# Sliding-window attention loop regrouped by block with the two head halves interleaved on the tensor engine, double-buffered probability tiles, and the gate-weight preload moved

A Trainium2 kernel in raw Bass for eight cores, reviewed for correctness before it was run.

## The reference

~~~python
import jax, jax.numpy as jnp
from jax import lax
import numpy as np
D_MODEL = 2048
BATCH = 8
SEQ = 2048
DEPTH = 1
N_META = 16
D_RNN = D_MODEL
N_RNN_BLOCKS = 8
RNN_BLOCK = D_RNN // N_RNN_BLOCKS
CONV_WIDTH = 4
LRU_C = 8.0
LRU_MIN_RAD = 0.9
LRU_MAX_RAD = 0.999
HEAD_DIM = 64
N_Q_HEADS = D_MODEL // HEAD_DIM
N_KV_HEADS = N_Q_HEADS // 8
GROUP = N_Q_HEADS // N_KV_HEADS
D_ATTN = N_Q_HEADS * HEAD_DIM
D_KV = N_KV_HEADS * HEAD_DIM
WINDOW = 128
BLOCK = 128
ROPE_THETA = 10000.0
NEG_INF = -1e30
N_BRANCHES = 2
LN_EPS = 1e-5
DEEPNORM_ALPHA = (2.0 * DEPTH) ** 0.25
DEEPNORM_BETA = (8.0 * DEPTH) ** -0.25
OFF_GR = D_RNN
OFF_Q = 2 * D_RNN
OFF_K = OFF_Q + D_ATTN
OFF_V = OFF_K + D_KV
OFF_GA = OFF_V + D_KV
OFF_G = OFF_GA + D_ATTN
D_IN = OFF_G + N_BRANCHES * D_MODEL
kernel_name = "hybrid_rglru_swa_sink_gated_merge"
def layer_norm(x, g, b):
    xf = x.astype(jnp.float32)
    mu = xf.mean(-1, keepdims=True)
    var = jnp.square(xf - mu).mean(-1, keepdims=True)
    y = (xf - mu) * lax.rsqrt(var + LN_EPS)
    return (y * g.astype(jnp.float32) + b.astype(jnp.float32)).astype(x.dtype)
def rope(x, pos):
    half = HEAD_DIM // 2
    inv = ROPE_THETA ** (-jnp.arange(half, dtype=jnp.float32) / half)
    ang = pos.astype(jnp.float32)[:, None] * inv[None, :]
    cos = jnp.cos(ang)[None, :, None, :]
    sin = jnp.sin(ang)[None, :, None, :]
    xf = x.astype(jnp.float32)
    x1, x2 = xf[..., :half], xf[..., half:]
    return jnp.concatenate([x1 * cos - x2 * sin, x2 * cos + x1 * sin], axis=-1).astype(x.dtype)
def causal_depthwise_conv(x, w, b):
    T = x.shape[1]
    xp = jnp.pad(x, ((0, 0), (CONV_WIDTH - 1, 0), (0, 0)))
    y = b
    for k in range(CONV_WIDTH):
        s = CONV_WIDTH - 1 - k
        y = y + w[k] * xp[:, s:s + T]
    return y
def rg_lru(x, w_ra, b_ra, w_ri, b_ri, lam):
    B, T, _ = x.shape
    xb = x.reshape(B, T, N_RNN_BLOCKS, RNN_BLOCK)
    gate_r = jax.nn.sigmoid((jnp.einsum('btnc,ncd->btnd', xb, w_ra).reshape(B, T, D_RNN) + b_ra).astype(jnp.float32))
    gate_i = jax.nn.sigmoid((jnp.einsum('btnc,ncd->btnd', xb, w_ri).reshape(B, T, D_RNN) + b_ri).astype(jnp.float32))
    log_a = LRU_C * gate_r * jax.nn.log_sigmoid(lam.astype(jnp.float32))
    a = jnp.exp(log_a)
    mult = jnp.sqrt(-jnp.expm1(2.0 * log_a))
    mult = jnp.where((jnp.arange(T) == 0)[None, :, None], 1.0, mult)
    u = mult * gate_i * x.astype(jnp.float32)
    def combine(left, right):
        a1, b1 = left
        a2, b2 = right
        return a1 * a2, a2 * b1 + b2
    _, h = lax.associative_scan(combine, (a, u), axis=1)
    return h.astype(x.dtype)
def sliding_window_sink_attention(q, k, v, sinks):
    B, T = q.shape[:2]
    pad = BLOCK - N_META
    Lp = T + pad
    NB = Lp // BLOCK
    padf = lambda t: jnp.pad(t, ((0, 0), (pad, 0), (0, 0), (0, 0)))
    qb = padf(q).reshape(B, NB, BLOCK, N_KV_HEADS, GROUP, HEAD_DIM)
    kb = padf(k).reshape(B, NB, BLOCK, N_KV_HEADS, HEAD_DIM)
    vb = padf(v).reshape(B, NB, BLOCK, N_KV_HEADS, HEAD_DIM)
    def banded(t):
        prev = jnp.pad(t, ((0, 0), (1, 0), (0, 0), (0, 0), (0, 0)))[:, :NB]
        meta = jnp.broadcast_to(t[:, :1, pad:], (B, NB, N_META, N_KV_HEADS, HEAD_DIM))
        return jnp.concatenate([meta, prev, t], axis=2)
    kk, vv = banded(kb), banded(vb)
    qi = jnp.arange(NB)[:, None] * BLOCK + jnp.arange(BLOCK)[None, :]
    jb = (jnp.arange(NB)[:, None] - 1) * BLOCK + jnp.arange(2 * BLOCK)[None, :]
    jm = pad + jnp.arange(N_META)
    band_ok = ((jb[:, None, :] >= BLOCK) & (jb[:, None, :] <= qi[:, :, None])
               & (qi[:, :, None] - jb[:, None, :] < WINDOW))
    meta_ok = jnp.broadcast_to(jm[None, None, :] <= qi[:, :, None], (NB, BLOCK, N_META))
    mask = jnp.concatenate([meta_ok, band_ok], axis=-1)
    s = jnp.einsum('bnqkgd,bnskd->bnkgqs', qb, kk).astype(jnp.float32) * (HEAD_DIM ** -0.5)
    s = jnp.where(mask[None, :, None, None], s, NEG_INF)
    sink = sinks.astype(jnp.float32).reshape(N_KV_HEADS, GROUP)[None, None, :, :, None, None]
    m = jnp.maximum(s.max(-1, keepdims=True), sink)
    p = jnp.exp(s - m)
    denom = p.sum(-1, keepdims=True) + jnp.exp(sink - m)
    o = jnp.einsum('bnkgqs,bnskd->bnqkgd', (p / denom).astype(v.dtype), vv)
    return o.reshape(B, Lp, D_ATTN)[:, pad:]
def hybrid_layer(h, pos, w_in, b_in, conv_w, conv_b, w_ra, b_ra, w_ri, b_ri, lam, sinks,
                 w_rnn_out, w_attn_out, w_o, b_o, ln_g, ln_b):
    B, T, _ = h.shape
    z = h @ w_in + b_in
    xr, gr, q, k, v, ga, mg = jnp.split(z, [OFF_GR, OFF_Q, OFF_K, OFF_V, OFF_GA, OFF_G], axis=-1)
    hr = rg_lru(causal_depthwise_conv(xr, conv_w, conv_b), w_ra, b_ra, w_ri, b_ri, lam)
    y_a = (hr * jax.nn.silu(gr)) @ w_rnn_out
    q = rope(q.reshape(B, T, N_Q_HEADS, HEAD_DIM), pos)
    k = rope(k.reshape(B, T, N_KV_HEADS, HEAD_DIM), pos)
    v = v.reshape(B, T, N_KV_HEADS, HEAD_DIM)
    o = sliding_window_sink_attention(q, k, v, sinks)
    y_b = (o * jax.nn.silu(ga)) @ w_attn_out
    g = jax.nn.sigmoid(mg.astype(jnp.float32)).astype(h.dtype)
    mixed = g[..., :D_MODEL] * y_a + g[..., D_MODEL:] * y_b
    out = mixed @ w_o + b_o
    return layer_norm(DEEPNORM_ALPHA * h + out, ln_g, ln_b)
def setup_inputs(seed: int = 0) -> dict:
    key = jax.random.key(seed)
    ks = jax.random.split(key, 24)
    f32 = jnp.float32
    nrm = lambda k, shape, scale: jax.random.normal(k, shape, f32) * scale
    u = jax.random.uniform(ks[12], (DEPTH, D_RNN), f32, LRU_MIN_RAD, LRU_MAX_RAD)
    s_rad = u ** (1.0 / LRU_C)
    lru_lambda = jnp.log(s_rad) - jnp.log1p(-s_rad)
    return {
        "x": jax.random.normal(ks[0], (BATCH, SEQ, D_MODEL), f32),
        "meta_tokens": nrm(ks[1], (N_META, D_MODEL), 1.0),
        "ln_emb_g": 1.0 + nrm(ks[2], (D_MODEL,), 0.01),
        "ln_emb_b": nrm(ks[3], (D_MODEL,), 0.01),
        "w_in": nrm(ks[4], (DEPTH, D_MODEL, D_IN), D_MODEL ** -0.5),
        "b_in": nrm(ks[5], (DEPTH, D_IN), 0.01),
        "conv_w": nrm(ks[6], (DEPTH, CONV_WIDTH, D_RNN), CONV_WIDTH ** -0.5),
        "conv_b": nrm(ks[7], (DEPTH, D_RNN), 0.01),
        "w_ra": nrm(ks[8], (DEPTH, N_RNN_BLOCKS, RNN_BLOCK, RNN_BLOCK), RNN_BLOCK ** -0.5),
        "b_ra": nrm(ks[9], (DEPTH, D_RNN), 0.01),
        "w_ri": nrm(ks[10], (DEPTH, N_RNN_BLOCKS, RNN_BLOCK, RNN_BLOCK), RNN_BLOCK ** -0.5),
        "b_ri": nrm(ks[11], (DEPTH, D_RNN), 0.01),
        "lru_lambda": lru_lambda,
        "sinks": nrm(ks[13], (DEPTH, N_Q_HEADS), 0.5),
        "w_rnn_out": nrm(ks[14], (DEPTH, D_RNN, D_MODEL), D_RNN ** -0.5 * DEEPNORM_BETA),
        "w_attn_out": nrm(ks[15], (DEPTH, D_ATTN, D_MODEL), D_ATTN ** -0.5 * DEEPNORM_BETA),
        "w_o": nrm(ks[16], (DEPTH, D_MODEL, D_MODEL), D_MODEL ** -0.5 * DEEPNORM_BETA),
        "b_o": nrm(ks[17], (DEPTH, D_MODEL), 0.01),
        "ln_g": 1.0 + nrm(ks[18], (DEPTH, D_MODEL), 0.01),
        "ln_b": nrm(ks[19], (DEPTH, D_MODEL), 0.01),
    }
def reference(x, meta_tokens, ln_emb_g, ln_emb_b, w_in, b_in, conv_w, conv_b, w_ra, b_ra, w_ri, b_ri,
              lru_lambda, sinks, w_rnn_out, w_attn_out, w_o, b_o, ln_g, ln_b):
    B = x.shape[0]
    meta = jnp.broadcast_to(meta_tokens.astype(x.dtype)[None], (B, N_META, D_MODEL))
    h = jnp.concatenate([meta, x], axis=1)
    h = layer_norm(h, ln_emb_g, ln_emb_b)
    pos = jnp.arange(h.shape[1])
    for l in range(DEPTH):
        h = hybrid_layer(h, pos, w_in[l], b_in[l], conv_w[l], conv_b[l], w_ra[l], b_ra[l], w_ri[l], b_ri[l],
                         lru_lambda[l], sinks[l], w_rnn_out[l], w_attn_out[l], w_o[l], b_o[l], ln_g[l], ln_b[l])
    return h[:, N_META:]
~~~

## The kernel before

This version passed the check below.

Parts that the change does not touch are left out, as marked.

~~~python
import contextlib
import numpy as np
import ml_dtypes
import concourse.bass as bass
import concourse.mybir as mybir
from concourse.bass_utils import run_bass_kernel_spmd
F32 = mybir.dt.float32
BF16 = mybir.dt.bfloat16
AF = mybir.ActivationFunctionType
ALU = mybir.AluOpType
D = 2048
SEQ = 2048
NMETA = 16
NT = 1024
OFF_GR, OFF_Q, OFF_K, OFF_V, OFF_GA, OFF_G = 2048, 4096, 6144, 6400, 6656, 8704
D_IN = 12800
LN_EPS = 1e-5
ALPHA = 2.0 ** 0.25
ENGS = ("pe", "act", "dve", "pool", "sp")
DEBUG = False
class Prog:
    def __init__(self, nc):
# ... lines 23 to 39 left out
    def _emit_waits(self, eng, waits):
        for s, v in waits.items():
            self.seen[eng][s] = v
            self.q[eng].append(("wait", s, v))
    def _deps(self, eng, reads, writes):
        waits = {}
# ... lines 46 to 52 left out
    def _commit(self, tok, reads, writes):
        for k in reads:
            self.readers.setdefault(k, []).append(tok)
        for k in writes:
            self.lastw[k] = tok
            self.readers[k] = []
    def op(self, eng, fn, reads=(), writes=(), signal=True):
        reads = tuple(reads)
        writes = tuple(writes)
# ... lines 62 to 69 left out
    def dma(self, queue, sem, fn, reads=(), writes=()):
# ... lines 71 to 81 left out
        self.q[queue].append(("op", fn, sem, 16))
    def barrier(self):
        for e in ENGS:
            waits = {}
# ... lines 86 to 91 left out
    def emit(self):
        nc = self.nc
        with contextlib.ExitStack() as st:
            sems = {}
            for s in sorted(self.sem_names):
                sems[s] = st.enter_context(nc.semaphore("sem_" + s))
# ... lines 98 to 145 left out
def build_program():
    nc = bass.Bass("TRN2", target_bir_lowering=False)
    P = Prog(nc)
    def din(name, shape, dt=F32):
        return nc.dram_tensor(name, list(shape), dt, kind="ExternalInput").ap()
# ... lines 151 to 180 left out
    out_d = nc.dram_tensor("out", [SEQ, D], F32, kind="ExternalOutput").ap()
    dbg = {}
    if DEBUG:
        for nm, shp, dt in (("dbg_hT", [2, 128, 16, NMETA + NT], BF16), ("dbg_AT", [2, 128, 16, NT], BF16), ("dbg_OG", [2, 128, 16, NT], BF16),
                            ("dbg_MX", [2, 128, 16, NT], BF16), ("dbg_out", [2, 128, 8, D], F32), ("dbg_KT", [2, 128, 4, NMETA + 128 + NT], BF16),
                            ("dbg_Vt", [2, 128, 9, 4, 64], BF16)):
            dbg[nm] = nc.dram_tensor(nm, shp, dt, kind="ExternalOutput").ap()
# ... lines 188 to 192 left out
    with st:
        def sb(name, shape, dt):
            return st.enter_context(nc.sbuf_tensor("s_" + name, list(shape), dt))
        def psb(name):
            return st.enter_context(nc.psum_tensor("ps_" + name, [128, 512], F32))
# ... lines 198 to 233 left out
        RH_W = 8320
        RAO_W = 16384
        RW_W = 16384
# ... lines 237 to 239 left out
        RH = Region(rh_t[:], RH_W)
        RAO = Region(rao_t[:], RAO_W)
        RW = Region(rw_t[:], RW_W)
        Zb = [psb(f"zb{i}") for i in range(3)]
        Sb = [psb(f"sbk{i}") for i in range(3)]
        OB = psb("ob")
        DB = psb("db")
# ... lines 247 to 253 left out
        sctr = [0]
        def next_s():
            i = sctr[0] % 3
            sctr[0] += 1
# ... lines 258 to 268 left out
        def late_setup():
            ld(rotm[:], rm_d, "rotm")
            ld(mask_c[:], mc_d, "mask_c")
            ld(mask_p[:], mp_d, "mask_p")
            ld(bin_c[:], bin_d, "bin_c")
            ld(bk_c[:], bk_d, "bk_c")
# ... lines 275 to 279 left out
            ld(bv_bc[:], bv_d, "bv_bc")
            P.op("dve", lambda e: e.memset(ones[:], 1.0), writes=["ones"])
            P.op("dve", lambda e: e.memset(one_t[:], 1.0), writes=["one_t"])
            P.op("dve", lambda e: e.memset(halo[:], 0.0), writes=["halo"])
            P.op("dve", lambda e: e.memset(hlast[:], 0.0), writes=["hlast"])
            P.op("dve", lambda e: e.memset(vm[:], 0.0), writes=["vm"])
            P.op("dve", lambda e: e.tensor_scalar(out=hbin_c[:], in0=bin_c[:], scalar1=0.5, scalar2=None, op0=ALU.mult), reads=["bin_c"], writes=["hbin_c"])
            P.op("dve", lambda e: e.tensor_scalar(out=hbra[:], in0=hbra[:], scalar1=0.5, scalar2=None, op0=ALU.mult), reads=["hbra"], writes=["hbra"])
            P.op("dve", lambda e: e.tensor_scalar(out=hbri[:], in0=hbri[:], scalar1=0.5, scalar2=None, op0=ALU.mult), reads=["hbri"], writes=["hbri"])
            P.op("act", lambda e: e.activation(out=cl[:], in_=lam[:], func=AF.Exp, scale=-1.0), reads=["lam"], writes=["cl"])
            P.op("dve", lambda e: e.tensor_scalar(out=cl[:], in0=cl[:], scalar1=1.0, scalar2=None, op0=ALU.add), reads=["cl"], writes=["cl"])
            P.op("act", lambda e: e.activation(out=cl[:], in_=cl[:], func=AF.Ln), reads=["cl"], writes=["cl"])
            P.op("dve", lambda e: e.tensor_scalar(out=hcl[:], in0=cl[:], scalar1=-4.0, scalar2=None, op0=ALU.mult), reads=["cl"], writes=["hcl"])
            P.op("dve", lambda e: e.tensor_scalar(out=cl[:], in0=cl[:], scalar1=-8.0, scalar2=None, op0=ALU.mult), reads=["cl", "hcl"], writes=["cl"])
        hT = RH.take((16, NMETA + NT), BF16)
        AT = RAO.take((16, NT), BF16)
        OG = RAO.take((16, NT), BF16)
        KT = RW.take((4, NMETA + 128 + NT), BF16)
        Vt = RW.take((9, 4, 64), BF16)
        RW_MARK = RW.off
        wctr = [0]
# ... lines 301 to 311 left out
        def preload(load_fn):
            i = wctr[0] % 3
            wctr[0] += 1
            load_fn(wz[i], f"wz{i}")
            preq.append((wz[i], f"wz{i}"))
        def load_wg(nb):
            wgi = wg[nb % 2]
            wgk = f"wg{nb % 2}"
            P.dma("pool", wgk + "r", lambda e: e.dma_start(out=wgi[:, 0, :, :], in_=w_ra_d[nb].rearrange("(kc p) d -> p kc d", p=128)), writes=[wgk + "r"])
            P.dma("pool", wgk + "i", lambda e: e.dma_start(out=wgi[:, 1, :, :], in_=w_ri_d[nb].rearrange("(kc p) d -> p kc d", p=128)), writes=[wgk + "i"])
        def z_chunks(ps, with_meta):
            if ps == 0:
                ch = [(NMETA, 512), (NMETA + 512, 512)]
                if with_meta:
                    ch = [(0, NMETA)] + ch
                return ch
            return [(0, 512), (512, 512)]
        def ht_keys(ps, cs, n):
            if ps == 0:
                if cs == 0:
                    return ["hT_m"]
                b0 = (cs - NMETA) // 128
            else:
                b0 = cs // 128
            return [f"hT_{b0 + i}" for i in range((n + 127) // 128)]
        def do_pass(ps):
            OFF = NMETA if ps == 0 else 0
            W = OFF + NT
            pfx = f"p{ps}_"
            P.barrier()
            P.dma("pool", "wv", lambda e: e.dma_start(out=wv[:], in_=w_in_v[:, :, OFF_V:OFF_V + 256]), writes=["wv"])
            preload(load_kdup(0))
# ... lines 344 to 347 left out
            xnb = [RW.take((D,), F32) for _ in range(2)]
            blocks = ([("m", meta_d, NMETA, 0)] if ps == 0 else []) + [
                (str(b), x_d[ps * NT + b * 128: ps * NT + (b + 1) * 128, :], 128, OFF + b * 128) for b in range(8)]
            stA, stB = [], []
            lnbanks = [(Zb[0], "Z0"), (Zb[1], "Z1"), (Zb[2], "Z2"), (Sb[0], "S0"), (Sb[1], "S1"), (Sb[2], "S2")]
            lnctr = [0]
            for bi, (bn, src, n, col0) in enumerate(blocks):
                def A_(bi=bi, bn=bn, src=src, n=n, col0=col0):
                    xb = xbuf[bi % 2]
                    xn = xnb[bi % 2]
                    kx = pfx + f"xb{bi % 2}"
                    kn = pfx + f"xn{bi % 2}"
                    st_, mv_, rs_ = (stats, mv, rstd) if bi % 2 == 0 else (stats_b, mv_b, rstd_b)
                    sfx = "" if bi % 2 == 0 else "_b"
                    P.dma("sp", dsem(), (lambda xb, src, n: lambda e: e.dma_start(out=xb[0:n, :], in_=src))(xb, src, n), writes=[kx])
                    for j in range(4):
                        P.op("dve", (lambda xb, n, j, st_: lambda e: e.bn_stats(out=st_[0:n, j, :], in_=xb[0:n, j * 512:(j + 1) * 512]))(xb, n, j, st_), reads=[kx], writes=[f"stats{j}" + sfx])
                    P.op("dve", (lambda n, st_, mv_: lambda e: e.bn_aggr(out=mv_[0:n, :], in_=st_[0:n].rearrange("p a b -> p (a b)")))(n, st_, mv_), reads=[f"stats{j}" + sfx for j in range(4)], writes=["mv" + sfx])
                    P.op("act", (lambda n, mv_, rs_: lambda e: e.activation(out=rs_[0:n, :], in_=mv_[0:n, 1:2], func=AF.Sqrt, bias=eps_t[0:n, :]))(n, mv_, rs_), reads=["mv" + sfx, "eps_t"], writes=["rstd" + sfx])
                    P.op("dve", (lambda n, rs_: lambda e: e.reciprocal(out=rs_[0:n, :], in_=rs_[0:n, :]))(n, rs_), reads=["rstd" + sfx], writes=["rstd" + sfx])
                    P.op("dve", (lambda xb, xn, n, mv_, rs_: lambda e: e.tensor_scalar(out=xn[0:n, :], in0=xb[0:n, :], scalar1=mv_[0:n, 0:1], scalar2=rs_[0:n, 0:1], op0=ALU.subtract, op1=ALU.mult))(xb, xn, n, mv_, rs_), reads=[kx, "mv" + sfx, "rstd" + sfx], writes=[kn])
                def B_(bi=bi, bn=bn, src=src, n=n, col0=col0):
                    xn = xnb[bi % 2]
                    kn = pfx + f"xn{bi % 2}"
                    for g4 in range(4):
                        zb, zk = lnbanks[lnctr[0] % 6]
                        lnctr[0] += 1
                        for j in range(4):
                            kc = g4 * 4 + j
                            P.op("pe", (lambda zb, xn, n, j, kc: lambda e: e.transpose(out=zb[:, j * 128:j * 128 + n], in_=xn[0:n, kc * 128:(kc + 1) * 128], identity=ident[0:n, 0:n]))(zb, xn, n, j, kc), reads=[kn, "ident"], writes=[zk], signal=(j == 3))
                        for j in range(4):
                            kc = g4 * 4 + j
                            if g4 != 3:
                                P.op("act", (lambda zb, n, j, kc, col0: lambda e: e.activation(out=hT[:, kc, col0:col0 + n], in_=zb[:, j * 128:j * 128 + n], func=AF.Identity, scale=ge_c[:, kc:kc + 1], bias=be_c[:, kc:kc + 1]))(zb, n, j, kc, col0), reads=[zk, "ge_c", "be_c"], writes=[f"hT_{bn}_{kc}"])
                            else:
                                P.op("dve", (lambda zb, n, j, kc, col0: lambda e: e.tensor_scalar(out=hT[:, kc, col0:col0 + n], in0=zb[:, j * 128:j * 128 + n], scalar1=ge_c[:, kc:kc + 1], scalar2=be_c[:, kc:kc + 1], op0=ALU.mult, op1=ALU.add))(zb, n, j, kc, col0), reads=[zk, "ge_c", "be_c"], writes=[f"hT_{bn}_{kc}"])
                stA.append(A_)
                stB.append(B_)
            stA[0]()
            for bi in range(len(blocks)):
                if bi + 1 < len(blocks):
                    stA[bi + 1]()
                stB[bi]()
            if ps == 0:
                late_setup()
            def htk(ps, cs, n):
                ks = []
                for b in ht_keys(ps, cs, n):
                    bn = b[3:]
                    ks += [f"hT_{bn}_{kc}" for kc in range(16)]
                return ks
            P.barrier()
            RW.off = RW_MARK
            cosT = RW.take((W,), F32)
            sinT = RW.take((W,), F32)
            p0 = 0 if ps == 0 else NMETA + NT
            P.dma("sp", dsem(), lambda e: e.dma_start(out=cosT, in_=cos_d[:, p0:p0 + W]), writes=[pfx + "cosT"])
            P.dma("sp", dsem(), lambda e: e.dma_start(out=sinT, in_=sin_d[:, p0:p0 + W]), writes=[pfx + "sinT"])
            Qg = [RW.take((4, NT), BF16) for _ in range(2)]
            PT = [[RW.take((512,), BF16) for _ in range(2)] for _ in range(2)]
            kz = [RW.take((512,), F32) for _ in range(2)]
            t1b = [RW.take((512,), F32) for _ in range(2)]
            t2b = [RW.take((512,), F32) for _ in range(2)]
            tgb = [RW.take((512,), F32) for _ in range(1)]
            xgb = [RW.take((512,), F32) for _ in range(1)]
            rden = RW.take((512,), F32)
            ogt = RW.take((512,), F32)
            for bi, (bn, src, n, col0) in enumerate(blocks):
                zb, zk = next_z()
                for kc in range(16):
                    P.op("pe", (lambda zb, n, kc, col0: lambda e: e.matmul(zb[0:n, 0:256], lhsT=hT[:, kc, col0:col0 + n], rhs=wv[:, kc, :], start=(kc == 0), stop=(kc == 15)))(zb, n, kc, col0), reads=["wv", f"hT_{bn}_{kc}"], writes=[zk], signal=(kc == 15))
                if bn == "m":
                    P.op("dve", (lambda zb: lambda e: e.tensor_tensor(out=vm[0:16, :, :], in0=zb[0:16, 0:256].rearrange("p (a b) -> p a b", a=4), in1=bv_bc[0:16, :].rearrange("p (a b) -> p a b", a=4), op=ALU.add))(zb), reads=[zk, "bv_bc", "vm"], writes=["vm"])
                else:
                    slot = int(bn) + 1
                    P.op("dve", (lambda zb, slot: lambda e: e.tensor_tensor(out=Vt[:, slot, :, :], in0=zb[:, 0:256].rearrange("p (a b) -> p a b", a=4), in1=bv_bc[:, :].rearrange("p (a b) -> p a b", a=4), op=ALU.add))(zb, slot), reads=[zk, "bv_bc"], writes=[pfx + f"Vt{slot}"])
            if ps == 0:
                for v in range(8):
                    P.op("dve", (lambda v: lambda e: e.memset(ptm[v][:], 0.0))(v), writes=[f"ptm{v}"])
                    P.dma("sp", "csink", (lambda v: lambda e: e.dma_start(out=sinkst[32:33, :], in_=sink_d[v:v + 1, :]))(v), writes=["sinkst"])
                    P.op("act", (lambda v: lambda e: e.activation(out=ptm[v][32:33, :], in_=sinkst[32:33, :], func=AF.Exp))(v), reads=["sinkst"], writes=[f"ptm{v}"])
            rot_q = []
            att_q = []
            PUMP = [2]
            def pump(k):
                while rot_q:
                    rot_q.pop(0)()
                for _ in range(k):
                    if att_q:
                        att_q.pop(0)()
            def pump_all():
                while rot_q or att_q:
                    pump(4)
            def z_tile(load_fn, rhs_fn, rhs_keys_fn, chunks, epi):
                if preq:
                    w, wk = preq.pop(0)
                else:
                    i = wctr[0] % 3
                    wctr[0] += 1
                    w = wz[i]
                    wk = f"wz{i}"
                    load_fn(w, wk)
                for (cs, n) in chunks:
                    zb, zk = next_z()
                    for kc in range(16):
                        P.op("pe", (lambda zb, n, kc, cs, w: lambda e: e.matmul(zb[:, 0:n], lhsT=w[:, kc, :], rhs=rhs_fn(kc, cs, n), start=(kc == 0), stop=(kc == 15)))(zb, n, kc, cs, w), reads=[wk] + rhs_keys_fn(kc, cs, n), writes=[zk], signal=(kc == 15))
                    pump(PUMP[0])
                    epi(zb, zk, cs, n)
            def rhs_h(kc, cs, n):
# ... lines 457 to 460 left out
            def rope_epi(bias_ap, dst_fn, dst_key_fn):
                def epi(zb, zk, cs, n):
                    i = ectr[0] % 2
                    ectr[0] += 1
                    kzb, t1, t2 = kz[i], t1b[i], t2b[i]
                    P.op("act", lambda e: e.activation(out=kzb[:, 0:n], in_=zb[:, 0:n], func=AF.Identity, bias=bias_ap), reads=[zk, "bin_c", "bk_c"], writes=[pfx + f"kz{i}"])
                    def part2():
                        sbk, sk = next_s()
                        P.op("pe", lambda e: e.matmul(sbk[:, 0:n], lhsT=rotm[:], rhs=kzb[:, 0:n], start=True, stop=True), reads=[pfx + f"kz{i}", "rotm"], writes=[sk])
                        P.op("dve", lambda e: e.tensor_tensor(out=t1[:, 0:n], in0=kzb[:, 0:n], in1=cosT[:, cs:cs + n], op=ALU.mult), reads=[pfx + f"kz{i}", pfx + "cosT"], writes=[pfx + f"t1{i}"])
                        P.op("dve", lambda e: e.tensor_tensor(out=t2[:, 0:n], in0=sbk[:, 0:n], in1=sinT[:, cs:cs + n], op=ALU.mult), reads=[sk, pfx + "sinT"], writes=[pfx + f"t2{i}"])
                        P.op("dve", lambda e: e.tensor_tensor(out=dst_fn(cs, n), in0=t1[:, 0:n], in1=t2[:, 0:n], op=ALU.add), reads=[pfx + f"t1{i}", pfx + f"t2{i}"], writes=[dst_key_fn(cs, n)])
                    rot_q.append(part2)
                return epi
            def kcol(cs):
                return cs if (ps == 0 and cs < NMETA) else NMETA + 128 + (cs - OFF)
            if ps == 1:
                pass
            for kh in range(4):
                z_tile(load_kdup(kh), rhs_h, rhs_h_keys, z_chunks(ps, True),
                       rope_epi(bk_c[:, kh:kh + 1], (lambda kh: lambda cs, n: KT[:, kh, kcol(cs):kcol(cs) + n])(kh), (lambda kh: lambda cs, n: pfx + f"KT{kh}_{kcol(cs)}")(kh)))
            def kt_keys(kh, c0, n):
                ks = []
                if c0 < NMETA:
                    return [f"p0_KT{kh}_0"]
                if c0 < NMETA + 128:
                    return [f"KTprev{kh}"]
                cc = c0 - (NMETA + 128)
                base = (cc // 512) * 512
                return [pfx + f"KT{kh}_{NMETA + 128 + base}"]
            def attention_items(kh):
                qb = Qg[kh % 2]
                def mkA(n, half):
                    def A():
                        g = 8 * ps + n
                        q0 = n * 128
                        kcur = NMETA + 128 + n * 128
                        kprev = kcur - 128
                        r0 = half * 64
                        v = kh * 2 + half
                        ptc, ptp = PT[half]
                        qkeys = [pfx + f"Qg{kh % 2}_{i}_{(q0 // 512) * 512}" for i in range(4)]
                        s0, k0 = next_s()
                        P.op("pe", lambda e: e.matmul(s0[:, :].rearrange("p (a b) -> p a b", a=4), lhsT=KT[r0:r0 + 64, kh, kcur:kcur + 128], rhs=qb[r0:r0 + 64, :, q0:q0 + 128], start=True, stop=True), reads=qkeys + kt_keys(kh, kcur, 128), writes=[k0])
                        P.op("act", lambda e: e.activation(out=ptc, in_=s0[:, :], func=AF.Exp, scale=0.125), reads=[k0], writes=[pfx + f"ptc{half}"])
                        P.op("dve", lambda e: e.tensor_tensor(out=ptc.rearrange("p (a b) -> p a b", a=4), in0=ptc.rearrange("p (a b) -> p a b", a=4), in1=mask_c[:, :].unsqueeze(1).broadcast_to([128, 4, 128]), op=ALU.mult), reads=[pfx + f"ptc{half}", "mask_c"], writes=[pfx + f"ptc{half}"])
                        if g > 0:
                            s1, k1 = next_s()
                            P.op("pe", lambda e: e.matmul(s1[:, :].rearrange("p (a b) -> p a b", a=4), lhsT=KT[r0:r0 + 64, kh, kprev:kprev + 128], rhs=qb[r0:r0 + 64, :, q0:q0 + 128], start=True, stop=True), reads=qkeys + kt_keys(kh, kprev, 128), writes=[k1])
                            P.op("act", lambda e: e.activation(out=ptp, in_=s1[:, :], func=AF.Exp, scale=0.125), reads=[k1], writes=[pfx + f"ptp{half}"])
                            P.op("dve", lambda e: e.tensor_tensor(out=ptp.rearrange("p (a b) -> p a b", a=4), in0=ptp.rearrange("p (a b) -> p a b", a=4), in1=mask_p[:, :].unsqueeze(1).broadcast_to([128, 4, 128]), op=ALU.mult), reads=[pfx + f"ptp{half}", "mask_p"], writes=[pfx + f"ptp{half}"])
                        s2, k2 = next_s()
                        P.op("pe", lambda e: e.matmul(s2[0:16, :].rearrange("p (a b) -> p a b", a=4), lhsT=KT[r0:r0 + 64, kh, 0:NMETA], rhs=qb[r0:r0 + 64, :, q0:q0 + 128], start=True, stop=True), reads=qkeys + kt_keys(kh, 0, 16), writes=[k2])
                        P.op("act", lambda e: e.activation(out=ptm[v][0:16, :], in_=s2[0:16, :], func=AF.Exp, scale=0.125), reads=[k2], writes=[f"ptm{v}"])
                    return A
                def mkB(n, half):
                    def B():
                        g = 8 * ps + n
                        q0 = n * 128
                        r0 = half * 64
                        v = kh * 2 + half
                        ptc, ptp = PT[half]
                        seq = [(Vt[:, n + 1, kh, :], ones[:, :], ptc, 128, [pfx + f"ptc{half}", vt_key(n + 1)])]
                        if g > 0:
                            seq.append((Vt[:, n, kh, :], ones[:, :], ptp, 128, [pfx + f"ptp{half}", vt_key(n)]))
                        seq.append((vm[0:33, kh, :], ones[0:33, :], ptm[v][0:33, :], 33, [f"ptm{v}", "vm"]))
                        ns = len(seq)
                        for si, (vl, ol, pr, kk, rk) in enumerate(seq):
                            P.op("pe", lambda e, vl=vl, pr=pr, si=si: e.matmul(OB[r0:r0 + 64, :], lhsT=vl, rhs=pr, start=(si == 0), stop=(si == ns - 1)), reads=rk, writes=[f"OB{half}"], signal=(si == ns - 1))
                        for si, (vl, ol, pr, kk, rk) in enumerate(seq):
                            P.op("pe", lambda e, ol=ol, pr=pr, si=si: e.matmul(DB[r0:r0 + 64, :], lhsT=ol, rhs=pr, start=(si == 0), stop=(si == ns - 1)), reads=rk + ["ones"], writes=[f"DB{half}"], signal=(si == ns - 1))
                        if half == 1:
                            P.op("dve", lambda e: e.reciprocal(out=rden, in_=DB[:, :]), reads=["DB0", "DB1"], writes=[pfx + "rden"])
                            P.op("dve", lambda e: e.tensor_tensor(out=ogt, in0=OB[:, :], in1=rden, op=ALU.mult), reads=["OB0", "OB1", pfx + "rden"], writes=[pfx + "ogt"])
                            ogk = [pfx + f"OG{4 * kh + i}_{(q0 // 512) * 512}" for i in range(4)]
                            P.op("dve", lambda e: e.tensor_tensor(out=OG[:, 4 * kh:4 * kh + 4, q0:q0 + 128], in0=ogt.rearrange("p (a b) -> p a b", a=4), in1=OG[:, 4 * kh:4 * kh + 4, q0:q0 + 128], op=ALU.mult), reads=[pfx + "ogt"] + ogk, writes=ogk)
                    return B
                units = [(n, h) for n in range(8) for h in range(2)]
                As = [mkA(n, h) for (n, h) in units]
                Bs = [mkB(n, h) for (n, h) in units]
                items = [As[0], As[1]]
                for i in range(16):
                    items.append(Bs[i])
                    if i + 2 < 16:
                        items.append(As[i + 2])
                return items
            def vt_key(slot):
                if slot == 0:
                    return "Vtprev"
                return pfx + f"Vt{slot}"
            def ga_epi(j):
                def epi(zb, zk, cs, n):
                    i = 0
                    tg, xg = tgb[i], xgb[i]
                    ct = OFF_GA // 128 + j
                    t0 = cs - OFF
                    P.op("act", lambda e: e.activation(out=tg[:, 0:n], in_=zb[:, 0:n], func=AF.Tanh, scale=0.5, bias=hbin_c[:, ct:ct + 1]), reads=[zk, "hbin_c"], writes=[pfx + f"tg{i}"])
                    P.op("act", lambda e: e.activation(out=xg[:, 0:n], in_=zb[:, 0:n], func=AF.Identity, bias=bin_c[:, ct:ct + 1]), reads=[zk, "bin_c"], writes=[pfx + f"xg{i}"])
                    P.op("dve", lambda e: e.scalar_tensor_tensor(out=OG[:, j, t0:t0 + n], in0=tg[:, 0:n], scalar=1.0, in1=xg[:, 0:n], op0=ALU.add, op1=ALU.mult), reads=[pfx + f"tg{i}", pfx + f"xg{i}"], writes=[pfx + f"OG{j}_{t0}"])
                return epi
            for kh in range(4):
                for i4 in range(4):
                    j = 4 * kh + i4
                    z_tile(load_win(OFF_GA + 128 * j), rhs_h, rhs_h_keys, z_chunks(ps, False), ga_epi(j))
                for i4 in range(4):
                    j = 4 * kh + i4
                    ct = OFF_Q // 128 + j
                    z_tile(load_win(OFF_Q + 128 * j), rhs_h, rhs_h_keys, z_chunks(ps, False),
                           rope_epi(bin_c[:, ct:ct + 1], (lambda kh, i4: lambda cs, n: Qg[kh % 2][:, i4, cs - OFF:cs - OFF + n])(kh, i4), (lambda kh, i4: lambda cs, n: pfx + f"Qg{kh % 2}_{i4}_{cs - OFF}")(kh, i4)))
                att_q.extend(attention_items(kh))
            pump_all()
            if ps == 0:
                for kh in range(4):
                    P.op("dve", (lambda kh: lambda e: e.tensor_copy(out=KT[:, kh, NMETA:NMETA + 128], in_=KT[:, kh, NMETA + NT:NMETA + NT + 128]))(kh), reads=[f"p0_KT{kh}_{NMETA + 128 + 512}"], writes=[f"KTprev{kh}"])
                P.op("dve", lambda e: e.tensor_copy(out=Vt[:, 0, :, :], in_=Vt[:, 8, :, :]), reads=["p0_Vt8"], writes=["Vtprev"])
            preload(load_win(0))
            preload(load_win(128))
            load_wg(0)
            P.barrier()
            zpool[0] = [(Zb[0], "Z0"), (Zb[1], "Z1"), (Zb[2], "Z2")] + [(OB, "OBz"), (DB, "DBz")]
            RW.off = RW_MARK
            xr = RW.take((2, 3 + W), F32)
            xc = RW.take((2, W), F32)
            xcb = RW.take((2, W), BF16)
            wv_f32 = wv[:].rearrange("p a b -> p (a b)").bitcast(F32)
            trb = [RW.take((W,), F32), wv_f32[:, 0:W]]
            tib = [RW.take((W,), F32) for _ in range(2)]
            a2b = [RW.take((W,), F32) for _ in range(2)]
            hb = [RW.take((W,), F32) for _ in range(2)]
            tg2 = [KT[:, 2, NMETA + 128:NMETA + 128 + NT].bitcast(F32), KT[:, 0, NMETA + 128:NMETA + 128 + NT].bitcast(F32)]
            xg2 = [KT[:, 3, NMETA + 128:NMETA + 128 + NT].bitcast(F32), KT[:, 1, NMETA + 128:NMETA + 128 + NT].bitcast(F32)]
            grctr = [0]
            def xr_epi(ft):
                f2 = ft % 2
                def epi(zb, zk, cs, n):
                    P.op("act", lambda e: e.activation(out=xr[:, f2, 3 + cs:3 + cs + n], in_=zb[:, 0:n], func=AF.Identity, bias=bin_c[:, ft:ft + 1]), reads=[zk, "bin_c"], writes=[pfx + f"xr{f2}_{cs}"])
                return epi
            def gr_epi(ft):
                f2 = ft % 2
                def epi(zb, zk, cs, n):
                    i = grctr[0] % 2
                    grctr[0] += 1
                    tg, xg = tg2[i], xg2[i]
                    ct = OFF_GR // 128 + ft
                    t0 = cs - OFF
                    P.op("act", lambda e: e.activation(out=tg[:, 0:n], in_=zb[:, 0:n], func=AF.Tanh, scale=0.5, bias=hbin_c[:, ct:ct + 1]), reads=[zk, "hbin_c"], writes=[pfx + f"tgr{i}"])
                    P.op("act", lambda e: e.activation(out=xg[:, 0:n], in_=zb[:, 0:n], func=AF.Identity, bias=bin_c[:, ct:ct + 1]), reads=[zk, "bin_c"], writes=[pfx + f"xgr{i}"])
                    P.op("dve", lambda e: e.scalar_tensor_tensor(out=tg[:, 0:n], in0=tg[:, 0:n], scalar=1.0, in1=xg[:, 0:n], op0=ALU.add, op1=ALU.mult), reads=[pfx + f"tgr{i}", pfx + f"xgr{i}"], writes=[pfx + f"tgr{i}"])
                    P.op("dve", lambda e: e.tensor_tensor(out=AT[:, ft, t0:t0 + n], in0=tg[:, 0:n], in1=hb[f2][:, cs:cs + n], op=ALU.mult), reads=[pfx + f"tgr{i}", pfx + f"h{f2}"], writes=[pfx + f"AT{ft}_{t0}"])
                return epi
            chunks_m = z_chunks(ps, True)
            for nb in range(8):
                wgi = wg[nb % 2]
                wgk = f"wg{nb % 2}"
                if nb + 1 < 8:
                    load_wg(nb + 1)
# ... lines 617 to 632 left out
                for f2 in range(2):
                    ft = 2 * nb + f2
                    tr, ti = trb[f2], tib[f2]
                    for gi, (tdst, hbias, tkey) in enumerate(((tr, hbra, "tr"), (ti, hbri, "ti"))):
                        for (cs, n) in chunks_m:
                            sbk, sk = next_s()
                            for kc2 in range(2):
                                P.op("pe", (lambda sbk, n, gi, kc2, f2, cs, wgi: lambda e: e.matmul(sbk[:, 0:n], lhsT=wgi[:, gi, kc2, f2 * 128:(f2 + 1) * 128], rhs=xcb[:, kc2, cs:cs + n], start=(kc2 == 0), stop=(kc2 == 1)))(sbk, n, gi, kc2, f2, cs, wgi), reads=[wgk + ("r" if gi == 0 else "i"), pfx + f"xcb{kc2}"], writes=[sk], signal=(kc2 == 1))
                            P.op("act", (lambda sbk, n, cs, tdst, hbias, ft: lambda e: e.activation(out=tdst[:, cs:cs + n], in_=sbk[:, 0:n], func=AF.Tanh, scale=0.5, bias=hbias[:, ft:ft + 1]))(sbk, n, cs, tdst, hbias, ft), reads=[sk, "hbra", "hbri"], writes=[pfx + f"{tkey}{f2}_{cs}"])
                for f2 in range(2):
                    ft = 2 * nb + f2
                    tr = trb[f2]
                    a2 = a2b[f2]
                    trk = [pfx + f"tr{f2}_{cs}" for (cs, n) in chunks_m]
                    P.op("act", (lambda a2, tr, ft: lambda e: e.activation(out=a2, in_=tr, func=AF.Exp, scale=cl[:, ft:ft + 1], bias=cl[:, ft:ft + 1]))(a2, tr, ft), reads=trk + ["cl"], writes=[pfx + f"a2{f2}"])
                    P.op("act", (lambda tr, ft: lambda e: e.activation(out=tr, in_=tr, func=AF.Exp, scale=hcl[:, ft:ft + 1], bias=hcl[:, ft:ft + 1]))(tr, ft), reads=trk + ["hcl", pfx + f"a2{f2}"], writes=[pfx + f"aa{f2}"] + trk)
                    P.op("act", (lambda a2: lambda e: e.activation(out=a2, in_=a2, func=AF.Sqrt, scale=-1.0, bias=one_t[:, :]))(a2), reads=[pfx + f"a2{f2}", "one_t"], writes=[pfx + f"a2{f2}"])
                for f2 in range(2):
                    ft = 2 * nb + f2
# ... lines 652 to 664 left out
            preload(load_win(OFF_G + D))
            P.barrier()
            zpool[0] = [(Zb[0], "Z0"), (Zb[1], "Z1"), (Zb[2], "Z2")] + [(OB, "OBz"), (DB, "DBz"), (Sb[0], "S0"), (Sb[1], "S1"), (Sb[2], "S2")]
            RW.off = RW_MARK
            MX = RW.take((16, NT), BF16)
# ... lines 670 to 673 left out
            def mg_epi(dst, dkey, ct):
                def epi(zb, zk, cs, n):
                    t0 = cs - OFF
                    P.op("act", lambda e: e.activation(out=dst[:, t0:t0 + n], in_=zb[:, 0:n], func=AF.Tanh, scale=0.5, bias=hbin_c[:, ct:ct + 1]), reads=[zk, "hbin_c"], writes=[dkey + f"_{t0}"])
                return epi
            def load_w(view, c0):
                def f(w, wk):
                    P.dma("pool", wk, lambda e: e.dma_start(out=w[:], in_=view[:, :, c0:c0 + 128]), writes=[wk])
                return f
            def y_epi(tsrc, tkey, mdst, mkey_fn, final_c=None, mother=None):
                def epi(zb, zk, t0, n):
                    i = (t0 // 512) % 2
                    P.op("dve", lambda e: e.scalar_tensor_tensor(out=mdst[i][:, 0:n], in0=tsrc[:, t0:t0 + n], scalar=1.0, in1=zb[:, 0:n], op0=ALU.add, op1=ALU.mult), reads=[zk, tkey + f"_{t0}"], writes=[mkey_fn(i)])
                    if final_c is not None:
                        P.op("dve", lambda e: e.tensor_tensor(out=MX[:, final_c, t0:t0 + n], in0=mother[i][:, 0:n], in1=mdst[i][:, 0:n], op=ALU.add), reads=[pfx + f"m1_{i}", pfx + f"m2_{i}"], writes=[pfx + f"MX{final_c}_{t0}"])
                return epi
            ychunks = [(0, 512), (512, 512)]
            for c in range(16):
# ... lines 692 to 694 left out
                z_tile(load_w(w_rnn_v, 128 * c), lambda kc, cs, n: AT[:, kc, cs:cs + n], lambda kc, cs, n: [pfx + f"AT{kc}_{cs}"], ychunks,
                       y_epi(tA[i], pfx + "tA", m1, lambda ii: pfx + f"m1_{ii}"))
                z_tile(load_w(w_att_v, 128 * c), lambda kc, cs, n: OG[:, kc, cs:cs + n], lambda kc, cs, n: [pfx + f"OG{kc}_{cs}"], ychunks,
                       y_epi(tB[i], pfx + "tB", m2, lambda ii: pfx + f"m2_{ii}", final_c=c, mother=m1))
            P.barrier()
            if DEBUG:
                P.dma("sp", "dbg1", lambda e: e.dma_start(out=dbg["dbg_hT"][ps], in_=hT), writes=["dbg1"])
                P.dma("sp", "dbg2", lambda e: e.dma_start(out=dbg["dbg_AT"][ps], in_=AT), writes=["dbg2"])
                P.dma("sp", "dbg3", lambda e: e.dma_start(out=dbg["dbg_OG"][ps], in_=OG), writes=["dbg3"])
                P.dma("sp", "dbg4", lambda e: e.dma_start(out=dbg["dbg_MX"][ps], in_=MX), writes=["dbg4"])
                P.dma("sp", "dbg5", lambda e: e.dma_start(out=dbg["dbg_KT"][ps], in_=KT), writes=["dbg5"])
                P.dma("sp", "dbg6", lambda e: e.dma_start(out=dbg["dbg_Vt"][ps], in_=Vt), writes=["dbg6"])
                P.barrier()
            RH.reset()
            Gp = RH.take((D,), F32)
            Bp = RH.take((D,), F32)
            LG = RH.take((D,), F32)
            LB = RH.take((D,), F32)
# ... lines 713 to 728 left out
            P.dma("sp", dsem(), lambda e: e.dma_start(out=LB, in_=lbbc_d), writes=[pfx + "LB"])
            P.op("dve", lambda e: e.tensor_scalar(out=Gp, in0=Gp, scalar1=ALPHA, scalar2=None, op0=ALU.mult), reads=[pfx + "Gp"], writes=[pfx + "Gp"])
            P.op("dve", lambda e: e.scalar_tensor_tensor(out=Bp, in0=Bp, scalar=ALPHA, in1=yf0, op0=ALU.mult, op1=ALU.add), reads=[pfx + "Bp", pfx + "yf0"], writes=[pfx + "Bp"])
            banks = [(Zb[0], "Z0"), (Zb[1], "Z1"), (Zb[2], "Z2"), (Sb[0], "S0"), (Sb[1], "S1"), (Sb[2], "S2"), (OB, "OBf"), (DB, "DBf")]
# ... lines 733 to 778 left out
def _host_layout(inp):
# ... lines 780 to 784 left out
    bk = np.stack([np.tile(b_in[OFF_K + 64 * kh:OFF_K + 64 * kh + 64], 2) for kh in range(4)], axis=1)
# ... lines 786 to 809 left out
    cos_t = np.ascontiguousarray(np.tile(np.cos(ang).astype(f), (4, 1)))
    sin_t = np.ascontiguousarray(np.tile(np.sin(ang).astype(f), (4, 1)))
# ... lines 812 to 855 left out
~~~

## The change

The change issues the two 64-row halves of each attention block side by side, so that score matmuls on different row groups and value matmuls on different column groups of the PE array can overlap. Probability tiles become double-buffered by block parity; the second set borrows the gate-weight buffers `wg`, which are idle during attention. Scores for block n+1 are issued ahead of the value matmuls of block n, and the pump rate is halved to fit the larger work items. The first gate-weight load moves behind the barrier that ends the attention phase, because its memory now holds probabilities until then.

~~~diff
--- before.py
+++ after.py
@@ -403,9 +403,10 @@
             p0 = 0 if ps == 0 else NMETA + NT
             P.dma("sp", dsem(), lambda e: e.dma_start(out=cosT, in_=cos_d[:, p0:p0 + W]), writes=[pfx + "cosT"])
             P.dma("sp", dsem(), lambda e: e.dma_start(out=sinT, in_=sin_d[:, p0:p0 + W]), writes=[pfx + "sinT"])
             Qg = [RW.take((4, NT), BF16) for _ in range(2)]
-            PT = [[RW.take((512,), BF16) for _ in range(2)] for _ in range(2)]
+            PT = [[[RW.take((512,), BF16) for _ in range(2)] for _ in range(2)],
+                  [[wg[i][:].rearrange("p a b c -> p (a b c)")[:, j * 512:(j + 1) * 512] for j in range(2)] for i in range(2)]]
             kz = [RW.take((512,), F32) for _ in range(2)]
             t1b = [RW.take((512,), F32) for _ in range(2)]
             t2b = [RW.take((512,), F32) for _ in range(2)]
             tgb = [RW.take((512,), F32) for _ in range(1)]
@@ -427,9 +428,9 @@
                     P.dma("sp", "csink", (lambda v: lambda e: e.dma_start(out=sinkst[32:33, :], in_=sink_d[v:v + 1, :]))(v), writes=["sinkst"])
                     P.op("act", (lambda v: lambda e: e.activation(out=ptm[v][32:33, :], in_=sinkst[32:33, :], func=AF.Exp))(v), reads=["sinkst"], writes=[f"ptm{v}"])
             rot_q = []
             att_q = []
-            PUMP = [2]
+            PUMP = [1]
             def pump(k):
                 while rot_q:
                     rot_q.pop(0)()
                 for _ in range(k):
@@ -489,61 +490,72 @@
                 base = (cc // 512) * 512
                 return [pfx + f"KT{kh}_{NMETA + 128 + base}"]
             def attention_items(kh):
                 qb = Qg[kh % 2]
-                def mkA(n, half):
+                def mkA(n, which):
                     def A():
                         g = 8 * ps + n
                         q0 = n * 128
                         kcur = NMETA + 128 + n * 128
                         kprev = kcur - 128
-                        r0 = half * 64
-                        v = kh * 2 + half
-                        ptc, ptp = PT[half]
                         qkeys = [pfx + f"Qg{kh % 2}_{i}_{(q0 // 512) * 512}" for i in range(4)]
-                        s0, k0 = next_s()
-                        P.op("pe", lambda e: e.matmul(s0[:, :].rearrange("p (a b) -> p a b", a=4), lhsT=KT[r0:r0 + 64, kh, kcur:kcur + 128], rhs=qb[r0:r0 + 64, :, q0:q0 + 128], start=True, stop=True), reads=qkeys + kt_keys(kh, kcur, 128), writes=[k0])
-                        P.op("act", lambda e: e.activation(out=ptc, in_=s0[:, :], func=AF.Exp, scale=0.125), reads=[k0], writes=[pfx + f"ptc{half}"])
-                        P.op("dve", lambda e: e.tensor_tensor(out=ptc.rearrange("p (a b) -> p a b", a=4), in0=ptc.rearrange("p (a b) -> p a b", a=4), in1=mask_c[:, :].unsqueeze(1).broadcast_to([128, 4, 128]), op=ALU.mult), reads=[pfx + f"ptc{half}", "mask_c"], writes=[pfx + f"ptc{half}"])
-                        if g > 0:
-                            s1, k1 = next_s()
-                            P.op("pe", lambda e: e.matmul(s1[:, :].rearrange("p (a b) -> p a b", a=4), lhsT=KT[r0:r0 + 64, kh, kprev:kprev + 128], rhs=qb[r0:r0 + 64, :, q0:q0 + 128], start=True, stop=True), reads=qkeys + kt_keys(kh, kprev, 128), writes=[k1])
-                            P.op("act", lambda e: e.activation(out=ptp, in_=s1[:, :], func=AF.Exp, scale=0.125), reads=[k1], writes=[pfx + f"ptp{half}"])
-                            P.op("dve", lambda e: e.tensor_tensor(out=ptp.rearrange("p (a b) -> p a b", a=4), in0=ptp.rearrange("p (a b) -> p a b", a=4), in1=mask_p[:, :].unsqueeze(1).broadcast_to([128, 4, 128]), op=ALU.mult), reads=[pfx + f"ptp{half}", "mask_p"], writes=[pfx + f"ptp{half}"])
-                        s2, k2 = next_s()
-                        P.op("pe", lambda e: e.matmul(s2[0:16, :].rearrange("p (a b) -> p a b", a=4), lhsT=KT[r0:r0 + 64, kh, 0:NMETA], rhs=qb[r0:r0 + 64, :, q0:q0 + 128], start=True, stop=True), reads=qkeys + kt_keys(kh, 0, 16), writes=[k2])
-                        P.op("act", lambda e: e.activation(out=ptm[v][0:16, :], in_=s2[0:16, :], func=AF.Exp, scale=0.125), reads=[k2], writes=[f"ptm{v}"])
+                        parts = ([("c", kcur, 128, mask_c)] + ([("p", kprev, 128, mask_p)] if g > 0 else [])) if which == "s" else [("m", 0, NMETA, None)]
+                        for (nm, k0, nk, msk) in parts:
+                            pair = []
+                            for half in range(2):
+                                r0 = half * 64
+                                sb_, sk = next_s()
+                                pair.append((sb_, sk))
+                                P.op("pe", lambda e, sb_=sb_, r0=r0, k0=k0, nk=nk: e.matmul(sb_[0:nk, :].rearrange("p (a b) -> p a b", a=4), lhsT=KT[r0:r0 + 64, kh, k0:k0 + nk], rhs=qb[r0:r0 + 64, :, q0:q0 + 128], start=True, stop=True), reads=qkeys + kt_keys(kh, k0, nk), writes=[sk])
+                            for half in range(2):
+                                sb_, sk = pair[half]
+                                if nm == "m":
+                                    v = kh * 2 + half
+                                    P.op("act", lambda e, sb_=sb_, v=v: e.activation(out=ptm[v][0:16, :], in_=sb_[0:16, :], func=AF.Exp, scale=0.125), reads=[sk], writes=[f"ptm{v}"])
+                                    continue
+                                pt = PT[n % 2][half][0 if nm == "c" else 1]
+                                pk = f"pt{nm}{n % 2}{half}"
+                                P.op("act", lambda e, sb_=sb_, pt=pt: e.activation(out=pt, in_=sb_[:, :], func=AF.Exp, scale=0.125), reads=[sk], writes=[pk])
+                                P.op("dve", lambda e, pt=pt, msk=msk: e.tensor_tensor(out=pt.rearrange("p (a b) -> p a b", a=4), in0=pt.rearrange("p (a b) -> p a b", a=4), in1=msk[:, :].unsqueeze(1).broadcast_to([128, 4, 128]), op=ALU.mult), reads=[pk, "mask_" + nm], writes=[pk])
                     return A
-                def mkB(n, half):
+                def mkB(n):
                     def B():
                         g = 8 * ps + n
                         q0 = n * 128
-                        r0 = half * 64
-                        v = kh * 2 + half
-                        ptc, ptp = PT[half]
-                        seq = [(Vt[:, n + 1, kh, :], ones[:, :], ptc, 128, [pfx + f"ptc{half}", vt_key(n + 1)])]
-                        if g > 0:
-                            seq.append((Vt[:, n, kh, :], ones[:, :], ptp, 128, [pfx + f"ptp{half}", vt_key(n)]))
-                        seq.append((vm[0:33, kh, :], ones[0:33, :], ptm[v][0:33, :], 33, [f"ptm{v}", "vm"]))
-                        ns = len(seq)
-                        for si, (vl, ol, pr, kk, rk) in enumerate(seq):
-                            P.op("pe", lambda e, vl=vl, pr=pr, si=si: e.matmul(OB[r0:r0 + 64, :], lhsT=vl, rhs=pr, start=(si == 0), stop=(si == ns - 1)), reads=rk, writes=[f"OB{half}"], signal=(si == ns - 1))
-                        for si, (vl, ol, pr, kk, rk) in enumerate(seq):
-                            P.op("pe", lambda e, ol=ol, pr=pr, si=si: e.matmul(DB[r0:r0 + 64, :], lhsT=ol, rhs=pr, start=(si == 0), stop=(si == ns - 1)), reads=rk + ["ones"], writes=[f"DB{half}"], signal=(si == ns - 1))
-                        if half == 1:
-                            P.op("dve", lambda e: e.reciprocal(out=rden, in_=DB[:, :]), reads=["DB0", "DB1"], writes=[pfx + "rden"])
-                            P.op("dve", lambda e: e.tensor_tensor(out=ogt, in0=OB[:, :], in1=rden, op=ALU.mult), reads=["OB0", "OB1", pfx + "rden"], writes=[pfx + "ogt"])
-                            ogk = [pfx + f"OG{4 * kh + i}_{(q0 // 512) * 512}" for i in range(4)]
-                            P.op("dve", lambda e: e.tensor_tensor(out=OG[:, 4 * kh:4 * kh + 4, q0:q0 + 128], in0=ogt.rearrange("p (a b) -> p a b", a=4), in1=OG[:, 4 * kh:4 * kh + 4, q0:q0 + 128], op=ALU.mult), reads=[pfx + "ogt"] + ogk, writes=ogk)
+                        seqs = []
+                        for half in range(2):
+                            v = kh * 2 + half
+                            ptc, ptp = PT[n % 2][half]
+                            seq = [(Vt[:, n + 1, kh, :], ones[:, :], ptc, [f"ptc{n % 2}{half}", vt_key(n + 1)])]
+                            if g > 0:
+                                seq.append((Vt[:, n, kh, :], ones[:, :], ptp, [f"ptp{n % 2}{half}", vt_key(n)]))
+                            seq.append((vm[0:33, kh, :], ones[0:33, :], ptm[v][0:33, :], [f"ptm{v}", "vm"]))
+                            seqs.append(seq)
+                        ns = len(seqs[0])
+                        for (bank, bkey, which) in ((OB, "OB", 0), (DB, "DB", 1)):
+                            for si in range(ns):
+                                for half in range(2):
+                                    r0 = half * 64
+                                    vl, ol, pr, rk = seqs[half][si]
+                                    w_ = vl if which == 0 else ol
+                                    P.op("pe", lambda e, bank=bank, w_=w_, pr=pr, si=si, r0=r0: e.matmul(bank[r0:r0 + 64, :], lhsT=w_, rhs=pr, start=(si == 0), stop=(si == ns - 1)), reads=rk + ["ones"], writes=[f"{bkey}{half}"], signal=(si == ns - 1))
+                        P.op("dve", lambda e: e.reciprocal(out=rden, in_=DB[:, :]), reads=["DB0", "DB1"], writes=[pfx + "rden"])
+                        P.op("dve", lambda e: e.tensor_tensor(out=ogt, in0=OB[:, :], in1=rden, op=ALU.mult), reads=["OB0", "OB1", pfx + "rden"], writes=[pfx + "ogt"])
+                        ogk = [pfx + f"OG{4 * kh + i}_{(q0 // 512) * 512}" for i in range(4)]
+                        P.op("dve", lambda e: e.tensor_tensor(out=OG[:, 4 * kh:4 * kh + 4, q0:q0 + 128], in0=ogt.rearrange("p (a b) -> p a b", a=4), in1=OG[:, 4 * kh:4 * kh + 4, q0:q0 + 128], op=ALU.mult), reads=[pfx + "ogt"] + ogk, writes=ogk)
                     return B
-                units = [(n, h) for n in range(8) for h in range(2)]
-                As = [mkA(n, h) for (n, h) in units]
-                Bs = [mkB(n, h) for (n, h) in units]
-                items = [As[0], As[1]]
-                for i in range(16):
-                    items.append(Bs[i])
-                    if i + 2 < 16:
-                        items.append(As[i + 2])
+                def both(f, h):
+                    def run():
+                        f()
+                        h()
+                    return run
+                items = [both(mkA(0, "m"), mkA(0, "s"))]
+                for n in range(8):
+                    if n + 1 < 8:
+                        items.append(mkA(n + 1, "s"))
+                        items.append(both(mkB(n), mkA(n + 1, "m")))
+                    else:
+                        items.append(mkB(n))
                 return items
             def vt_key(slot):
                 if slot == 0:
                     return "Vtprev"
@@ -574,10 +586,10 @@
                     P.op("dve", (lambda kh: lambda e: e.tensor_copy(out=KT[:, kh, NMETA:NMETA + 128], in_=KT[:, kh, NMETA + NT:NMETA + NT + 128]))(kh), reads=[f"p0_KT{kh}_{NMETA + 128 + 512}"], writes=[f"KTprev{kh}"])
                 P.op("dve", lambda e: e.tensor_copy(out=Vt[:, 0, :, :], in_=Vt[:, 8, :, :]), reads=["p0_Vt8"], writes=["Vtprev"])
             preload(load_win(0))
             preload(load_win(128))
+            P.barrier()
             load_wg(0)
-            P.barrier()
             zpool[0] = [(Zb[0], "Z0"), (Zb[1], "Z1"), (Zb[2], "Z2")] + [(OB, "OBz"), (DB, "DBz")]
             RW.off = RW_MARK
             xr = RW.take((2, 3 + W), F32)
             xc = RW.take((2, W), F32)
~~~

## The check

The check is the build for the chip, then a run in the instruction-level simulator with its race detector on. The run must end, and the outputs must be finite and agree with the reference within bounds. The ways it can end:

A. it passes
B. a data race: two accesses to the same memory (SBUF, PSUM or DRAM) that nothing orders, a PSUM bank conflict among them
C. a semaphore race: a wait that different increments can meet, or an increment or clear that is not ordered with a wait and can change what the wait sees
D. deadlock or hang: instructions wait on each other for ever, whether the build finds the cycle, the simulator stops, or the run times out
E. NaN or inf turns up in an output or on the way
F. wrong values: finite, but they differ from the reference by more than the check allows
G. a read of memory that was never written or still holds another tile's data, or an access out of bounds
H. the build refuses the kernel: no space, an operand or instruction that the hardware rules do not allow, or a check of the builder such as low-precision accumulation
I. the chip stops the program with an error

## The review, before the run

**Borrowed `wg` memory (largest new hazard).** `PT[1][half]` is `wg[half]` flattened and cut into two slices of 512. From `wgi[:, gi, kc2, f2 * 128:...]` and `load_wg`, each `wg` holds 2·2·256 = 1024 elements per partition, so both slices fit. It feeds a matmul against the BF16 `xcb`, so it should be BF16.

The probability keys (`ptc1h`, `ptp1h`) differ from the DMA keys `wg0r`/`wg0i`, so the tracker cannot see the alias and only barriers order the two uses.
- Leaving attention: `P.barrier()` now precedes `load_wg(0)`, so the pool queue waits before it issues the DMA. `load_wg(1)` is issued later, inside the `nb` loop.
- Entering pass 1: the gate matmuls of pass 0 that read `wg` are followed by several barriers, including the first statement of `do_pass`.
- In pass 0 nothing shown loads `wg` before attention.

**Probability tiles.** The emitted order is A(0,m), A(0,s); A(1,s); B(0), A(1,m); A(2,s); B(1), A(2,m), and so on. A(n+2,s) rewrites parity n%2 only after B(n) has been emitted. B(7) of one `kh` reads parity 1, while the next `kh` starts on parity 0, last read by B(6). Keys `pt{c,p}{n%2}{half}` carry ACT write, DVE mask, PE read and the next ACT write. Dropping `pfx` is harmless.

**`ptm[v]`.** It stays single-buffered, but A(n+1,"m") follows B(n) in the same item, and key `ptm{v}` orders the write behind the read. Rows 16–32 are untouched.

**Score banks.** There are three S banks and at most two outstanding: both matmuls of a pair, then both ACT reads. The second pair takes the third bank and then the first, whose reader is already emitted. The two row groups of a pair always write different banks.

**OB and DB (least trust).** Two accumulation groups are now open at once in one bank. The order is start on rows 0–63, start on rows 64–127, then accumulation on each. By the Trainium skill's PSUM page, a starting matmul clears written-bits only in the 32-partition quadrants it writes. M=64 at 0 and at 64 gives quadrants 0–1 and 2–3, so the groups are independent. A simulator that cleared the whole bank would lose the first half's partial sum.

The DVE reads wait on both `OB0`/`OB1` or `DB0`/`DB1`. The next block's matmuls wait on those reads through the same keys.

**Signals.** `signal=(si == ns - 1)` fires once per half and bank. Earlier unsignalled matmuls of the second half may be covered by the first half's increment, which comes later in PE program order. Matmuls complete in order, so this is sound. No other engine's op is emitted inside a group, so no wait can point at an increment that depends on it. Increment counts per block are unchanged.

**Pump count.** There are 1 + 7·2 + 1 = 16 items per `kh`, and 8 tiles × 2 chunks = 16 pumps at `PUMP = [1]`. Attention for `kh` therefore drains before Q of `kh+2` reuses `Qg[kh % 2]`. `rot_q` is emptied first in every `pump`, so the last Q chunk is written before its first reader. `pump_all` finishes before the `KTprev`/`Vtprev` copies.

**Closures.** `sb_`, `r0`, `k0`, `nk`, `pt`, `msk`, `v`, `bank`, `w_`, `pr` and `si` are bound as defaults. `q0`, `ns` and `kh` are fixed per call. `"mask_" + nm` gives the existing keys.

**Indices and numerics.** Block 0 of pass 0 drops the previous part in both A and B, so `ns` is 2 and agrees across halves. Key columns, masks, the sink row and the scale match the old code. RW still takes four 512-wide probability tiles, so space is unchanged, and every probability tile is fully written before it is read.

Chances: A 88, B 4, C 1, D 1, E 1, F 3, G 1, H 1, I 0.

Forecast: A

## The result

The version passed the check. It also gave the right result on a Trainium2 chip.

## Which parts matter

Each of these was run through the same check:

- the change without its part at lines 578 to 579 (from `load_wg(0)`) of the kernel before: failed with a data race ("RaceCondition: Single-core race (core 0) / WRITE(s_wg0) without proper synchronization with prior op WRITE(s_wg0) that updates sem_wg0r to 16, but this WRITE only waited on sem_wg0r >= 0. The prior op is SDMA packets on SWDGE queue 0 (qPoolDynamic) engines 0,1,2,3,4,5,6,7,8,9,10,11,12,13,14,15 (#43 on engine 0). / Prior Instruction I-21005 :  PL DMACopy out=[dt.bfloat16@s_wg0_set:[[1024, 128], [256, 2], [1, 256]]] in=[dt.float32@w_ra_set:[[256, 128], [32768, 2], [1, 256]]] queue=qPoolDynamic mode=Copy oob_is_err=True cce_op=AluOpType.bypass single_packet")

## Why

**The borrowed gate buffers.** Odd blocks keep their probabilities in `wg[i]`, through `PT[1]`. Their keys (`ptc1{half}`, `ptp1{half}`) share nothing with the DMA keys `wg0r` and `wg0i`, so no dependency is derived between the two uses. What separates them at the end of attention is the new order: `P.barrier()`, then `load_wg(0)`.

The run with that part left out decides this point. With `load_wg(0)` still ahead of the barrier, the check reported a write to `s_wg0` that "only waited on sem_wg0r >= 0" against a prior DMA write.

- The prior op is a `PL DMACopy` from `w_ra`. It takes `sem_wg0r` to 16, its first increment, so it is the first load of that half, in pass 0.
- That load fills `wgi[:, 0, :, :]`, which is elements 0 to 511. This is the `j = 0` slice, the current-block probability tile of half 0 on odd blocks. The later write's instruction is not printed; by the code it is an Exp or a mask multiply into that tile.
- `load_wg(0)` is emitted after `pump_all()`, but it sits on the pool queue, and emission order does not hold that queue behind ACT, DVE or PE. All 16 items of `kh = 3` are emitted after the last z tile, so the DMA can overtake them.

The same message gives a row of 1024 bf16 elements, so two slices of 512 fit exactly. Entry to pass 1 is covered by the barriers after the gate matmuls, including the `P.barrier()` at the head of `do_pass`.

**Emitting ahead.** A(n+1,"s") is emitted before B(n). It goes to the other parity, `PT[n % 2][half]`, so B(n) still reads its own tiles. Indexing tiles and keys by `half` alone would have put block n+1's scores under block n's values with every key wait satisfied: wrong values, no race (not run). `ptm[v]` has one buffer, and `both(mkB(n), mkA(n + 1, "m"))` keeps its rewrite behind the read. Emitting "m" with "s" would break it the same way (not run).

**Two open groups per bank.** Rows 0–63 and 64–127 of OB, and of DB, accumulate alternately. The Trainium skill's page "PSUM — Partial Sum Buffer" says a starting matmul clears written-bits only in the 32-partition quadrants it writes. The halves own quadrants 0–1 and 2–3, so neither start clears the other's bits. Interleaving two groups on the same rows and columns would have lost a partial sum (not run). The DVE reads name both half keys, and the next block's writes wait on those reads.

**Score pairs.** The two row groups take consecutive `next_s()` banks, so they never write one bank together. Keys S0 to S2 order each reuse behind the last read of that bank, which is ACT's for scores and DVE's for the rope products.

**Counts.** Each `kh` has 1 + 7·2 + 1 = 16 items. Eight tiles of two chunks give 16 pumps of one item. Attention for `kh` is therefore emitted before Q of `kh + 2` rewrites `Qg[kh % 2]`. The eight GA pumps at the head of `kh + 2` leave further slack.

**Not settled.** Only the barrier move was tested alone. The parity buffers, the interleaved groups and the item order rest on code reading plus the passing whole. Most of the bodies of `barrier`, `_deps` and `op` is left out above. No timing is shown, so whether the halves overlap in the array is open.

## On a chip

The version gave the right result on a Trainium2 chip, so for that run nothing about correctness stays open. One place where the values themselves have to be compared is the pair of interleaved groups in OB and DB: the PSUM page of the Trainium skill says the chip raises no error when one group clears another's written-bits, so only a comparison of values shows it.

## The review in hindsight

The forecast was right. The step that decided it was the first one: the keys of the probability tiles and of the gate-weight DMA differ, "so the tracker cannot see the alias and only barriers order the two uses", followed by the check that `P.barrier()` now precedes `load_wg(0)`. The run without that move failed at exactly this buffer. The size and dtype inferred for `wg` (1024 bf16 elements per partition) are also borne out by the access pattern in the message.

The review calls the `wg` alias the largest hazard and gives "least trust" to OB and DB. The quadrant rule closed that second question for the chip; the doubt left was whether the simulator follows it, and the pass is in keeping with that. The review stops short of saying what the old order would do. All of `kh = 3`'s attention is emitted after the last z tile, so an early gate load could run into live probabilities.

## What to carry to other kernels

When a change lends a buffer to a second use under different dependency keys, list every access of the first use, the reads as well as the DMAs that fill the buffer, and find what orders each one against the borrowed use; a tracker that goes by keys sees no link between them. A DMA emitted after the compute in the source can still run before it, because its queue is held back only by its own waits. For two accumulation groups open in one PSUM bank that both begin with a starting matmul, check that they sit in different 32-partition quadrants.
